# A change to a kernel

A Trainium2 kernel in raw Bass. Each change is traced through the code before it is run; then its result is given, and at the end why.

## The inputs

From the reference program:

~~~python
D_MODEL = 1024
BATCH = 1
SEQ = 2048
DEPTH = 2
DEC_BATCH = 1
DEC_SEQ = 512
PAST_LEN = 128
N_MIXERS = 2
EPS = 1e-6
N_MEM = 256
MEM_HEADS = 4
MEM_HDIM = 64
MEM_WIDTH = MEM_HEADS * MEM_HDIM
MLA_HEADS = 12
QK_NOPE = 64
QK_ROPE = 32
QK_HEAD = QK_NOPE + QK_ROPE
V_HEAD = 64
Q_LORA = 384
KV_LORA = 256
MLA_WIDTH = MLA_HEADS * V_HEAD
ROPE_BASE = 10000.0
Q_BLOCK = 128
CHUNK = 128
SG_GROUPS = 8
SG_WIDTH = 768
SG_GDIM = SG_WIDTH // SG_GROUPS
BRANCH = MLA_WIDTH + MEM_WIDTH
IN_A = Q_LORA + KV_LORA + QK_ROPE + MEM_WIDTH + BRANCH
IN_B = 2 * SG_WIDTH + MEM_WIDTH + BRANCH
N_A = (DEPTH + 1) // 2
N_B = DEPTH // 2
kernel_name = 'hybrid_mla_sgu_memory_encoder'
_drawn_inputs = setup_inputs
def setup_inputs(seed: int = 0) -> dict:
    key = jax.random.key(seed)
    ks = jax.random.split(key, 22)
    f = jnp.float32
    def nrm(k, shape, scale):
        return jax.random.normal(k, shape, f) * scale
    def gain(k, shape):
        return 1.0 + 0.02 * jax.random.normal(k, shape, f)
    return {
        'x_prompt': nrm(ks[0], (BATCH, SEQ, D_MODEL), 1.0),
        'x_sample': nrm(ks[1], (DEC_BATCH, DEC_SEQ, D_MODEL), 1.0),
        'mem_prompt': nrm(ks[2], (BATCH, N_MEM, D_MODEL), 1.0),
        'mem_sample': nrm(ks[3], (DEC_BATCH, N_MEM, D_MODEL), 1.0),
        'ln_g': gain(ks[4], (DEPTH, D_MODEL)),
        'w_in_a': nrm(ks[5], (N_A, D_MODEL, IN_A), D_MODEL ** -0.5),
        'a_qlat_g': gain(ks[6], (N_A, Q_LORA)),
        'a_kvlat_g': gain(ks[7], (N_A, KV_LORA)),
        'a_w_uq': nrm(ks[8], (N_A, Q_LORA, MLA_HEADS * QK_HEAD), Q_LORA ** -0.5),
        'a_w_ukv': nrm(ks[9], (N_A, KV_LORA, MLA_HEADS * (QK_NOPE + V_HEAD)), KV_LORA ** -0.5),
        'a_q_norm_g': gain(ks[10], (N_A, QK_HEAD)),
        'a_k_norm_g': gain(ks[11], (N_A, QK_HEAD)),
        'w_in_b': nrm(ks[12], (N_B, D_MODEL, IN_B), D_MODEL ** -0.5),
        'b_v_norm_g': gain(ks[13], (N_B, SG_WIDTH)),
        'b_w_s': nrm(ks[14], (N_B, SG_GROUPS, CHUNK, CHUNK), CHUNK ** -0.5),
        'b_bias': 1.0 + 0.1 * jax.random.normal(ks[15], (N_B, SG_GROUPS, CHUNK), f),
        'mem_norm_g': gain(ks[16], (DEPTH, D_MODEL)),
        'w_mem_kv': nrm(ks[17], (DEPTH, D_MODEL, 2 * MEM_WIDTH), D_MODEL ** -0.5),
        'mem_q_norm_g': gain(ks[18], (DEPTH, MEM_HDIM)),
        'mem_k_norm_g': gain(ks[19], (DEPTH, MEM_HDIM)),
        'w_out': nrm(ks[20], (DEPTH, BRANCH, D_MODEL), BRANCH ** -0.5),
    }
def setup_inputs(seed=0):
    import zlib
    import numpy as np
    out = dict(_drawn_inputs(seed))
    spreads = {}
    factors = {'ln_g': 4.082,
     'a_qlat_g': 8.0,
     'a_kvlat_g': 8.0,
     'a_q_norm_g': 8.0,
     'a_k_norm_g': 8.0,
     'b_v_norm_g': 8.0,
     'mem_norm_g': 8.0,
     'mem_q_norm_g': 8.0,
     'mem_k_norm_g': 8.0}
    for name, (base, spread) in spreads.items():
        noise = np.random.default_rng([zlib.crc32(name.encode()), seed]).standard_normal(out[name].shape)
        drawn = base * np.exp(spread * noise) if base else spread * noise
        out[name] = __import__('jax').numpy.asarray(drawn.astype(out[name].dtype))
    for name, factor in factors.items():
        out[name] = (out[name] * factor).astype(out[name].dtype)
    return out
~~~

## The kernel

This version passes the check below. Parts that the changes do not touch are left out, as marked.

~~~python
from contextlib import ExitStack
import numpy as np
import concourse.bass as bass
from concourse import mybir
ALU = mybir.AluOpType
ACT = mybir.ActivationFunctionType
AX = mybir.AxisListType
F32 = mybir.dt.float32
F32R = mybir.dt.float32r
P = 128
D = 1024
KD = D // P
PROMPT, SAMPLE, MEM = 2048, 512, 256
TOK = PROMPT + SAMPLE
TILES = TOK // P
PT_TILES = PROMPT // P
MEM_TILES = 2 * MEM // P
EPS = 1e-6
QL, KVL, RP, NOPE, VH, NH = 384, 256, 32, 64, 64, 12
QK = NOPE + RP
LATK = (QL + KVL) // P
MH, MHD = 4, 64
MW = MH * MHD
MIX = 768
SGG, SGD = 8, 96
BLK = 512
def f32(ap):
    return ap.bitcast(F32)
# ... lines 29 to 46 left out
    def sb(self, name, shape, dt=F32):
        return self.ctx.enter_context(self.nc.sbuf_tensor(f"{self.name}_{name}", shape, dt))
# ... lines 49 to 53 left out
def after(eng, sem, value):
    if not isinstance(value, int) or value > 0:
        eng.wait_ge(sem, value)
# ... lines 57 to 60 left out
        self.loaded = [s.sem(f"w_loaded{n}") for n in range(self.SLOTS)]
# ... lines 62 to 74 left out
        at = n % self.slots * self.width
# ... lines 76 to 88 left out
        for name, rows, n in plan.parts:
# ... lines 90 to 105 left out
    def round_hi(self, act, a=0, b=None):
        for n, (name, k, _, _) in list(enumerate(self.plan.steps))[a:b]:
            act.wait_ge(self.plan.raw.loaded[n % self.plan.slots], self.plan.value[n])
            act.copy(self.hi[name][:, k, :], self.plan.slot(n)).then_inc(self.rounded, 1)
    def take_lo(self, dve, a=0, b=None):
        for n, (name, k, _, _) in list(enumerate(self.plan.steps))[a:b]:
            dve.wait_ge(self.rounded, n + 1)
            dve.tensor_tensor(self.lo[name][:, k, :], self.plan.slot(n), f32(self.hi[name][:, k, :]),
                              ALU.subtract).then_inc(self.split, 1)
# ... lines 115 to 117 left out
def product(pe, out, a_hi, a_lo, w_hi, w_lo, first, last):
    pe.matmul(out, a_hi, w_hi, start=first, stop=False)
    pe.matmul(out, a_hi, w_lo, start=False, stop=False)
    return pe.matmul(out, a_lo, w_hi, start=False, stop=last)
# ... lines 122 to 124 left out
        self.n, self.slot, self.half, self.known = j * 2 + a, a % 2, j + a // 2, isinstance(j, int)
    def within(self, tiles):
        return not self.known or 0 <= self.n < tiles
def run_tiles(eng, drain, step, peel=2):
# ... lines 129 to 135 left out
class NormTranspose:
    SLOTS = 3
    def __init__(self, s, K, order, gains, hT, banks, used, lean=False):
        self.K, self.order, self.gains, self.hT = K, order, gains, hT
        self.N = len(order)
        self.banks, self.used, self.lean = banks, used, lean
        self.at = {i: n for n, (i, _, _) in enumerate(order)}
# ... lines 143 to 150 left out
        self.g_in, self.sq, self.eps_in, self.rstd_in, self.xs_in, self.turned, self.hi_in, self.lo_in = (
            s.sem(n) for n in ("n_gains", "n_sq", "n_eps", "n_rstd_in", "n_xs_in", "n_turned", "n_hi_in",
                               "n_lo_in"))
# ... lines 154 to 161 stand in the diff
        for tile, rows in zip(self.g, self.gains):
            sp.dma_start(tile[:], rows.broadcast_to([P, D])).then_inc(self.g_in, 16)
# ... lines 164 to 173 left out
    def square(self, act, n):
        act.wait_ge(self.x_in[n % 2], (n // 2) * 16 + 16)
        after(act, self.sq, n)
        if self.lean:
            after(act, self.turned, (n - 1) * 2)
        out = self.xs[:, n % 2, :] if self.lean else self.junk[:]
        act.activation(out, self.x[:, n % 2, :], ACT.Square, scale=float(D) ** -0.5,
                       accum_out=self.ms[:, n % 2:n % 2 + 1]).then_inc(self.sq, 1)
# ... lines 182 to 204 left out
    def round_hi(self, act, n, half):
        act.wait_ge(self.turned, n * 2 + (half + 1))
        u = n % self.slots
        if half == 0:
            after(act, self.stored[u], (n // self.slots) * 16)
            after(act, self.used, self.products_before(n - self.slots + 1))
        act.copy(self.h[:, u, 0, half * BLK:(half + 1) * BLK], self.pt[half % self.banks][:]).then_inc(self.hi_in, 1)
    def take_lo(self, dve, n, half):
        hs = slice(half * BLK, (half + 1) * BLK)
        u = n % self.slots
        dve.wait_ge(self.hi_in, n * 2 + (half + 1))
        dve.tensor_tensor(self.h[:, u, 1, hs], self.pt[half % self.banks][:], f32(self.h[:, u, 0, hs]),
                          ALU.subtract).then_inc(self.lo_in, 1)
# ... lines 218 to 221 left out
def latents(nc, K, A, plan, following, order, gains, hT, latT, kpe_all):
    QW, KW = QL, KVL + RP
    with Space(nc, "lat") as s:
# ... lines 225 to 237 left out
        norm = NormTranspose(s, K, order, gains, hT, 2, mm)
# ... lines 239 to 243 left out
        with nc.Block() as block:
            @block.sync
            def _(sp):
# ... lines 247 to 266 left out
                for u in range(2):
# ... lines 268 to 279 stand in the diff
                        product(pe, a[:, 0, 0:QW], hh, hl, w.hi["wq"][:, k], w.lo["wq"][:, k],
                                k == 0, k == KD - 1)
# ... lines 282 to 284 left out
                def turn(i):
                    pe.wait_ge(normed, i + 1)
                    after(pe, lo_in, i)
                    for k in range(LATK):
                        m = pe.transpose(pt[:, k * P:(k + 1) * P], ln[:, i % 2, k * P:(k + 1) * P], K.ident[:])
                    m.then_inc(turned, 1)
# ... lines 291 to 301 stand in the diff
            @block.scalar
# ... lines 303 to 317 left out
                def round_hi(i):
                    act.wait_ge(turned, i + 1)
                    after(act, stored[i % 2], (i // 2) * 16)
                    act.copy(st[:, i % 2, 0, :], pt[:, 0:QL + KVL]).then_inc(hi_in, 1)
# ... lines 322 to 367 left out
                def take_lo(i):
                    dve.wait_ge(hi_in, i + 1)
                    dve.tensor_tensor(st[:, i % 2, 1, :], pt[:, 0:QL + KVL], f32(st[:, i % 2, 0, :]),
                                      ALU.subtract).then_inc(lo_in, 1)
# ... lines 372 to 385 left out
def heads(nc, K, A, plan, following, latT, kpe_all, qT, kT, vS):
    G, HPG = 3, 4
    H = RP // 2
    QW, NW = NH * QK, NH * NOPE
    KB = QW // P // G
    with Space(nc, "hd") as s:
# ... lines 392 to 409 left out
        ks = s.sb("ks", [P, NH, NOPE])
# ... lines 411 to 413 left out
        stq = s.sb("stq", [QK, G, HPG, 2, P], F32R)
        stk = s.sb("stk", [P, G, 2, KB, P], F32R)
# ... lines 416 to 418 left out
        tabs, made, gains, q_mm, kv_mm, q_sq, k_sq, q_red, k_red, q_mean, k_mean, q_rstd, k_rstd = (
            s.sem(n) for n in ("tabs", "made", "gains", "q_mm", "kv_mm", "q_sq", "k_sq", "q_red", "k_red",
                               "q_mean", "k_mean", "q_rstd", "k_rstd"))
        q_sc, k_sc, k_rope, q_m, q_rope, v_hi, v_lo, q_out, k_out = (
            s.sem(n) for n in ("q_sc", "k_sc", "k_rope", "q_m", "q_rope", "v_hi", "v_lo", "q_out", "k_out"))
        q_turned, k_turned, q_hi, k_hi, q_lo, k_lo = (
            s.sem(n) for n in ("q_turned", "k_turned", "q_hi", "k_hi", "q_lo", "k_lo"))
        lat_in = [s.sem(f"lat{u}") for u in range(2)]
        v_out = [s.sem(f"v_out{u}") for u in range(2)]
        q_st = [s.sem(f"q_st{c}") for c in range(G)]
        k_st = [s.sem(f"k_st{c}") for c in range(G)]
        TABLES, K_TABLES = 4, 9
        DRAIN = 2
        with nc.Block() as block:
            @block.sync
            def _(sp):
                def load_lat(t):
                    sp.dma_start(f32(lat[:, t.slot]), latT[bass.ds(t.n, 1)].rearrange(
# ... lines 437 to 451 stand in the diff
                                 ).then_inc(v_out[t.slot], 16)
# ... lines 453 to 475 left out
                for u in range(2):
# ... lines 477 to 483 stand in the diff
                    if c == 0:
# ... lines 485 to 541 left out
                def step(j, u):
                    queries(Tile(j, u), Tile(j, u, -2))
                    keys_values(Tile(j, u), Tile(j, u, -1))
                run_tiles(pe, DRAIN, step)
            @block.scalar
            def _(act):
                w.round_hi(act)
                def copy_q(t, c):
# ... lines 550 to 552 left out
                    after(act, q_st[c], t.n * 16)
                    act.activation(stq[:, c, :, 0], pt[1 - c % 2][0:QK], ACT.Copy,
# ... lines 555 to 561 stand in the diff
                    act.copy(vst[:, t.slot, :, 1, :], kv[:, :, NOPE:]).then_inc(v_hi, 1)
                def key_square(t):
                    act.wait_ge(kv_mm, t.n + 1)
# ... lines 565 to 646 left out
                def step(j, u):
                    t = Tile(j, u)
                    query_root(t)
                    query_rope(t)
                    key_root(t)
                    key_rope(t)
                run_tiles(pool, 0, step)
            @block.vector
            def _(dve):
# ... lines 656 to 658 left out
                def low_q(t, c):
                    dve.wait_ge(q_hi, t.n * G + (c + 1))
                    dve.scalar_tensor_tensor(stq[:, c, :, 1, :], pt[1 - c % 2][0:QK], gcol[:, 0:1],
                                             f32(stq[:, c, :, 0, :]), ALU.mult, ALU.subtract
                                             ).then_inc(q_lo, 1)
# ... lines 664 to 706 left out
                def step(j, u):
# ... lines 708 to 718 left out
                    if t1.within(TILES):
# ... lines 720 to 729 stand in the diff
    COUNT = NH * PARTS
    UNITS, ADDS, PIECES = 34, 29, 68
    LEAD = 22
    def __init__(self, n):
        self.n, self.head, self.part = n, n // self.PARTS, n % self.PARTS
# ... lines 735 to 737 left out
        self.slot, self.quad, self.kv = n % 2, n % 4, self.head % 2
        self.half, self.turn = n // 2, n // 4
# ... lines 740 to 751 left out
    head, rest = g // Chunk.UNITS, g % Chunk.UNITS
# ... lines 753 to 757 left out
def max_pieces(c, t):
    at = 2 * (c.g0 + t) + Chunk.LEAD
    head, rest = at // Chunk.PIECES, at % Chunk.PIECES
    ahead = Chunk(head * Chunk.PARTS + min(rest // 16, Chunk.PARTS - 1))
    return ahead, [at - ahead.mx0, at - ahead.mx0 + 1] if ahead.exists() else []
def attention(nc, K, qT, kT, vS, omix, sums_out):
# ... lines 764 to 769 stand in the diff
        v = s.sb("v", [P, 2, TILES, VR + 1], F32R)
# ... lines 771 to 781 left out
        half = s.sb("half", [VH, BLK])
# ... lines 783 to 793 left out
        q_load = [s.sem(f"q_load{u}") for u in range(4)]
        kh_load = [s.sem(f"kh_load{u}") for u in range(2)]
        kl_load = [s.sem(f"kl_load{u}") for u in range(2)]
        v_load = [s.sem(f"v_load{u}") for u in range(2)]
        row_in = [s.sem(f"row{u}") for u in range(2)]
# ... lines 799 to 804 stand in the diff
            return c.n > 0
        def free_of_sum(c, t):
# ... lines 807 to 809 left out
            return u.sum0 + max(at, 1)
        with nc.Block() as block:
# ... lines 812 to 824 stand in the diff
                                 ).then_inc(v_load[head % 2], 16)
# ... lines 826 to 876 left out
                for u in range(2):
                    n = 48 * (Chunk.COUNT) // 2 - (16 if u == 0 else 0)
                    sp.wait_ge(o_out[u], n + (16 if u != last.slot else 0))
            @block.tensor
            def _(pe):
                def scores(c, t):
# ... lines 883 to 889 stand in the diff
                        ks = slice((c.tile0 + 2 * t + b) * P, (c.tile0 + 2 * t + b + 1) * P)
                        pe.matmul(sc[g][:, b, :], kt[:, c.kv, 0, ks], qt[:, c.quad, 0, :], start=True,
# ... lines 892 to 896 left out
                    m.then_inc(scored, 1)
# ... lines 898 to 905 stand in the diff
                                  kt[0:QK, c.kv, 0, kb * BLK:(kb + 1) * BLK], start=True,
# ... lines 907 to 1043 left out
            def _(dve):
# ... lines 1045 to 1072 left out
                def step(c):
                    for t in range(c.pairs):
                        low_of(c, t)
                        if has_before(c) and t == 1:
                            halves(before(c, 1))
                        maxima(*max_pieces(c, t))
                run_chunks(dve, step)
# ... lines 1080 to 1087 stand in the diff
    return i, (u - back) % 2, not isinstance(i, int) or 0 <= i < TILES
# ... lines 1089 to 1091 left out
        self.rows = [x[n * per * P:(n + 1) * per * P, c0:c0 + width].rearrange("(k p) n -> p k n", p=P)
                     for n in range(KD // per)]
# ... lines 1094 to 1097 left out
def gate_memory(nc, K, plan, following, g_k, g_q, hT, first_row, omix, sgT, name, sums=None, inv_s=None):
    SC = float(MHD) ** -0.5
    TB = 2
    W = TB * P
    NB, FT = TILES // TB, D // P
    PAIRS = FT // 2
    with Space(nc, name) as s:
# ... lines 1105 to 1113 left out
        M = MemoryRows(s)
        h = s.sb("h", [P, 2, TB, 2, D], F32R)
        gk = s.sb("gk", [P, 1])
        kn = s.sb("kn", [P, MW])
        g = s.sb("g", [P, 1])
        sq = s.sb("sq", [P, MW])
# ... lines 1120 to 1127 stand in the diff
        inv = s.sb("inv", [P, MH])
        up = s.sb("up", [MHD, 2 * W])
        rows = s.sb("rows", [P, 2, NH * TOK // P]) if sums is not None else None
        gate = [s.ps(f"gate{u}", [P, 2, W]) for u in range(2)]
        q_ps = s.ps("q", [P, MW])
        s_ps = s.ps("s", [P, MH, MEM])
        p_ps = s.ps("p", [P, MH * 2, P])
        ot = s.ps("ot", [P, 2 * W])
        (g_in, q_mm, squared, red, mean_in, rstd_in, normed, turned, qh, ql, scored, top_in, ntop_in, exps,
         inv_in, pn_in, p_turned, ph, plo, valued, up_in, o_in, gate_mm, sg_in, rows_in, total_in, all_inv,
         inv_out) = (s.sem(n) for n in (
# ... lines 1139 to 1152 stand in the diff
        with nc.Block() as block:
# ... lines 1154 to 1202 left out
            def _(pe):
# ... lines 1204 to 1217 left out
                def turn_memory(i):
                    pe.wait_ge(k_normed, i + 1)
                    after(pe, k_lo, 4 * i)
                    for n in range(2):
                        m = pe.transpose(t_ps[:, n, :], kn[:, n * P:(n + 1) * P], K.ident[:])
                    m.then_inc(k_turned, 1)
                def q_of(i):
# ... lines 1225 to 1228 left out
                    for k in range(KD):
                        if i == 0 and k % 4 == 0:
                            w.ready(pe, "q", k // 4)
                        ks = slice(k * P, (k + 1) * P)
# ... lines 1233 to 1272 stand in the diff
                    after(pe, plo, i)
                    for n in range(MH * 2):
                        m = pe.transpose(p_ps[:, n, :], e[:, i % 2, n // 2, (n % 2) * P:(n % 2 + 1) * P],
                                         K.ident[:])
                    m.then_inc(p_turned, 1)
                def values(b, half):
# ... lines 1279 to 1282 left out
                    for n in range(2 * half, 2 * half + 2):
                        out = ot[:, (n % 2) * W:(n % 2 + 1) * W]
                        for c in range(2):
                            vt = M.v[:, group, c, n].rearrange("p a d -> p (a d)")
# ... lines 1287 to 1292 stand in the diff
                    gates(b, 0)
                    turn_q(i)
# ... lines 1295 to 1322 stand in the diff
                for i in range(TILES):
                    pool.wait_ge(mean_in, i + 1)
                    pool.tensor_tensor(rstd[:], mean[:], K.mhalf[:, 0:MH], ALU.pow).then_inc(rstd_in, 1)
            @block.scalar
            def _(act):
                def memory_parts(i):
# ... lines 1329 to 1331 left out
                    act.activation(sq[:], a[:, 0:MW], ACT.Square, scale=float(MHD) ** -0.5
                                   ).then_inc(k_sq, 1)
                    act.copy(M.v[:, i // 2, i % 2, :, 0, :],
# ... lines 1335 to 1356 stand in the diff
                    act.activation(sq[:], q_ps[:], ACT.Square, scale=float(MHD) ** -0.5
                                   ).then_inc(squared, 1)
# ... lines 1359 to 1365 stand in the diff
                    after(act, inv_in, i)
                    for n in range(MH):
                        act.activation(e[:, i % 2, n, :], s_ps[:, n, :], ACT.Exp, bias=ntop[:, n:n + 1],
                                       scale=SC, accum_out=total[:, n:n + 1]).then_inc(exps, 1)
# ... lines 1370 to 1373 left out
                def silu(b, pair):
                    m = b * PAIRS + pair
                    act.wait_ge(gate_mm, m + 1)
                    after(act, sg_out[m % 2], 16 * (m // 2))
                    act.activation(sg[:, m % 2, :], gate[m % 2][:].rearrange("p f t -> p (f t)"), ACT.Silu
                                   ).then_inc(sg_in, 1)
                def upper(b, half):
# ... lines 1381 to 1397 stand in the diff
                    upper(b, 1)
                    silu(b, 3)
                blocks(act, step)
            @block.vector
            def _(dve):
# ... lines 1403 to 1412 left out
                def memory_scale(i):
# ... lines 1414 to 1416 left out
                    dve.tensor_tensor(kn[:].rearrange("p (h n) -> p h n", h=MH),
                                      a[:, 0:MW].rearrange("p (h n) -> p h n", h=MH),
                                      rstd[:].rearrange("p (h o) -> p h o", o=1).broadcast_to(
# ... lines 1420 to 1436 stand in the diff
                w.take_lo(dve, 8, 9)
                for i in range(1, MEM_TILES):
                    memory_parts(i)
# ... lines 1440 to 1451 stand in the diff
                                      ALU.add).then_inc(red, 1)
                    dve.wait_ge(red, i + 1)
                    dve.tensor_scalar(mean[:], mean[:], EPS, 1.0, ALU.add, ALU.mult).then_inc(mean_in, 1)
                def norm_scale(i):
                    dve.wait_ge(rstd_in, i + 1)
                    after(dve, turned, i)
                    dve.tensor_tensor(qn[:].rearrange("p (h n) -> p h n", h=MH),
                                      q_ps[:].rearrange("p (h n) -> p h n", h=MH),
# ... lines 1460 to 1468 stand in the diff
                    dve.wait_ge(top_in, i + 1)
                    after(dve, exps, i * MH)
                    dve.tensor_scalar(ntop[:], top[:], -SC, None, ALU.mult).then_inc(ntop_in, 1)
                def divide(i):
                    dve.wait_ge(exps, i * MH + MH)
                    dve.reciprocal(inv[:], total[:]).then_inc(inv_in, 1)
                    dve.wait_ge(inv_in, i + 1)
                    for n in range(MH):
                        dve.tensor_scalar(e[:, i % 2, n, :], e[:, i % 2, n, :], inv[:, n:n + 1], None,
                                          ALU.mult).then_inc(pn_in, 1)
# ... lines 1479 to 1483 left out
                def halves(b, half):
# ... lines 1485 to 1503 stand in the diff
                blocks(dve, step)
def gated_output(nc, K, plan, following, omix, sgT, rows_of, rows_to, name, inv_s=None):
    DIV = MIX // P
    with Space(nc, name) as s:
# ... lines 1508 to 1522 left out
        with nc.Block() as block:
            @block.sync
            def _(sp):
                def load_o(i):
# ... lines 1527 to 1529 left out
                    if inv_s is not None:
                        for n in range(2):
                            rows = inv_s[:, ts].rearrange("(k e) (o t) -> e o k t", e=2, o=1)[n]
# ... lines 1533 to 1540 stand in the diff
                for i in range(TILES):
# ... lines 1542 to 1567 left out
            def _(act):
                def round_og(i):
                    act.wait_ge(mixed, i + 1)
# ... lines 1571 to 1579 stand in the diff
            def _(dve):
# ... lines 1581 to 1594 left out
                def add(i):
# ... lines 1596 to 1599 left out
                    dve.tensor_tensor(y[:, u, :], acc[u][:].rearrange("p c n -> p (c n)"), x[:, u, :],
# ... lines 1601 to 1609 stand in the diff
                    if i + 1 < TILES:
# ... lines 1611 to 1613 left out
def spatial(nc, K, A, plan, following, order, gains, hT, omix):
    G2, GR = SGG // 2, SGG // 2
    with Space(nc, "sg") as s:
# ... lines 1617 to 1625 left out
        v_hi = s.sb("v_hi", [P, SGG, 2, SGD], F32R)
        v_lo = s.sb("v_lo", [P, SGG, 2, SGD], F32R)
# ... lines 1628 to 1634 left out
        norm = NormTranspose(s, K, order, gains, hT, 1, mm, lean=True)
# ... lines 1636 to 1643 left out
        with nc.Block() as block:
# ... lines 1645 to 1688 left out
                def turn(i):
                    if here(i):
                        pe.wait_ge(o_in, (i // 2 + 1) * SGG)
                        after(pe, copied, i)
                        for k in range(MIX // P):
                            m = pe.transpose(pt[:, k * P:(k + 1) * P], uo[:, i % 4, k * P:(k + 1) * P], K.ident[:])
                        m.then_inc(turned, 1)
# ... lines 1696 to 1781 left out
            def _(dve):
# ... lines 1783 to 1802 left out
                def step(i):
# ... lines 1804 to 1812 left out
                    if here(i):
# ... lines 1814 to 1822 left out
                        dve.tensor_tensor(v_lo[:, :, n, :], parts, f32(v_hi[:, :, n, :]),
                                          ALU.subtract).then_inc(vl, 1)
                tiles(dve, step)
def build(nc, A):
    def scratch(name, shape):
# ... lines 1828 to 1835 stand in the diff
    inv_s = scratch("inv_s", [NH, TOK])
# ... lines 1837 to 1920 left out
    gq, gk = np.asarray(a_q_norm_g)[0], np.asarray(a_k_norm_g)[0]
# ... lines 1922 to 1953 left out
~~~

## The check

Each version is built for the chip and then run in the instruction-level simulator with its race detector on. The run must end, and the outputs must be finite and agree with the reference within bounds. A version can fail by a data race, a semaphore race, a deadlock, NaN or inf, wrong values, a read of memory that it has not written, or a refusal by the build. The simulator fills memory that was never written with NaN and refuses most reads of bytes that still belong to an earlier tile. The race detector takes semaphore waits and drains, with what follows from them, as order. Queue order serves between TensorE's matmuls and transposes, except in the row-tile case below; on another engine it does not order a compute instruction's write after an earlier compute instruction's read, whatever the distance. It also counts as data races, when nothing orders them, two engines on one PSUM bank and 32-partition quadrant, reads included; two matmuls from different row tiles of one tiling mode into one bank and quadrant; and two Pool instructions in which different Q7 cores both read or both write the same 16 partitions, the cores being counted from each operand's start partition. A wait on an engine's compute instruction covers its earlier compute instructions. Most reads of SBUF or PSUM bytes last written under another tensor's name are refused, padding included.

## Change 1, to the kernel above

~~~diff
--- before.py
+++ after.py
@@ -154,8 +154,7 @@
         self.x_in = [s.sem(f"n_x{u}") for u in range(2)]
         self.stored = [s.sem(f"n_stored{u}") for u in range(self.slots)]
     def between(self, a, b):
-        first = self.at[a] + 1 if a >= 0 else 0
-        return range(first, self.at[b] + 1 if b in self.at else self.N) if a < TILES - 1 else ()
+        return range(self.at[b], self.at[b + 1] if b + 1 in self.at else self.N) if 0 <= b < TILES else ()
     def products_before(self, n):
         return sum(1 for i, _, _ in self.order[:max(n, 0)] if i < TILES)
     def load_gains(self, sp):
@@ -268,12 +267,14 @@
                     sp.wait_ge(stored[u], 16 * TILES // 2)
             @block.tensor
             def _(pe):
-                def products(i):
+                def products(i, beside):
                     norm.ready(pe, i)
                     after(pe, normed, i - 1)
                     after(pe, kpe_in, i - 1)
                     a = acc[i % 2]
                     for k in range(KD):
+                        if beside and k in (2, 5):
+                            norm.turn(pe, beside[0], k // 5)
                         if i == 0:
                             w.ready(pe, "wkv", k)
                         hh, hl = (norm.part(i, n, k) for n in range(2))
@@ -291,11 +292,12 @@
                 for half in range(2):
                     norm.turn(pe, 0, half)
                 def step(i):
-                    for n in norm.between(i, i + 1):
+                    ahead = list(norm.between(i, i + 1))
+                    if ahead:
                         for half in range(2):
-                            norm.turn(pe, n, half)
+                            norm.turn(pe, ahead[0], half)
                     if here(i):
-                        products(i)
+                        products(i, ahead[1:])
                     if here(i - 1):
                         turn(i - 1)
                 steps(pe, step)
@@ -437,15 +439,12 @@
                         "o p a n -> (o p) a n")).then_inc(lat_in[t.slot], 16)
                 def store_q(t, c):
                     sp.wait_ge(q_lo, t.n * G + (c + 1))
-                    sp.dma_start(qT[c * HPG:(c + 1) * HPG, :, :, bass.ds(t.half * (2 * P) + t.slot * P, P)].rearrange(
-                        "h a d t -> d (h a) t"), f32(stq[:, c]).rearrange("d h a t -> d (h a) t")
-                        ).then_inc(q_st[c], 16)
+                    sp.dma_start(qT[bass.ds(t.n, 1), c].rearrange("o d h a t -> (o d) (h a t)"),
+                                 f32(stq[:, c]).rearrange("d h a t -> d (h a t)")).then_inc(q_st[c], 16)
                 def store_k(t, c):
                     sp.wait_ge(k_lo, t.n * G + (c + 1))
-                    for a in range(2):
-                        sp.dma_start(kT[a, c * KB * P:(c + 1) * KB * P, bass.ds(t.half * (2 * P) + t.slot * P, P)
-                                        ].rearrange("(b p) t -> p b t", p=P),
-                                     f32(stk[:, c, a])).then_inc(k_st[c], 16)
+                    sp.dma_start(kT[bass.ds(t.n, 1), c].rearrange("o p a b t -> (o p) (a b t)"),
+                                 f32(stk[:, c]).rearrange("p a b t -> p (a b t)")).then_inc(k_st[c], 16)
                 def store_v(t):
                     sp.wait_ge(v_lo, t.n + 1)
                     sp.dma_start(vS[bass.ds(t.n * P, P), :], f32(vst[:, t.slot]).rearrange("p h a n -> p (h a n)")
@@ -477,7 +476,7 @@
                     sp.wait_ge(v_out[u], 16 * TILES // 2)
                 for c in range(G):
                     sp.wait_ge(q_st[c], 16 * TILES)
-                    sp.wait_ge(k_st[c], 32 * TILES)
+                    sp.wait_ge(k_st[c], 16 * TILES)
             @block.tensor
             def _(pe):
                 def turn_k(t, c):
@@ -555,7 +554,7 @@
                                    scale=gcol[:, 0:1]).then_inc(q_hi, 1)
                 def copy_k(t, c):
                     act.wait_ge(k_turned, t.n * G + (c + 1))
-                    after(act, k_st[c], t.n * 32)
+                    after(act, k_st[c], t.n * 16)
                     act.copy(stk[:, c, 0, :], pt[c % 2][:, 0:KB]).then_inc(k_hi, 1)
                 def value_hi(t):
                     after(act, v_out[t.slot], t.half * 16)
@@ -720,10 +719,9 @@
                         low_q(t1, 0)
                         key_scale(t1)
                         low_q(t1, 1)
+                        low_q(t1, 2)
                     if t.within(TILES):
                         query_scale(t)
-                    if t1.within(TILES):
-                        low_q(t1, 2)
                 run_tiles(dve, DRAIN, step)
 class Chunk:
     PARTS = TOK // BLK
@@ -764,6 +762,7 @@
     SCALE = float(QK) ** -0.5
     VL, VR = VH, 2 * VH + 33
     ROW_LO, ROW_HI = VH, 96
+    HPG, KB, QT = 4, 3, BLK // P
     with Space(nc, "at") as s:
         kt = s.sb("kt", [QK + 1, 2, 2, TOK], F32R)
         qt = s.sb("qt", [QK + 1, 4, 2, BLK], F32R)
@@ -799,6 +798,13 @@
         o_out = [s.sem(f"o_out{u}") for u in range(2)]
         def loaded(c):
             return (c.head // 2 + 1) * 16
+        def key_pieces(head):
+            first, last = head * QK, (head + 1) * QK
+            for block in range(first // P, (last - 1) // P + 1):
+                a, b = max(first, block * P), min(last, (block + 1) * P)
+                yield a - first, block, a - block * P, b - a
+        def keys_loaded(c):
+            return 16 * sum(len(list(key_pieces(n))) for n in range(c.head % 2, c.head + 1, 2))
         def stored(c):
             return c.half * 48 - (16 if c.slot == 0 else 0)
         def has_before(c):
@@ -812,13 +818,17 @@
             @block.sync
             def _(sp):
                 def load_q(c):
-                    sp.dma_start(f32(qt[0:QK, c.quad]),
-                                 qT[c.head, :, :, c.part * BLK:(c.part + 1) * BLK].rearrange("a d t -> d a t")
-                                 ).then_inc(q_load[c.quad], 16)
+                    group, at = c.head // HPG, c.head % HPG
+                    for a in range(2):
+                        sp.dma_start(f32(qt[0:QK, c.quad, a]).rearrange("d (t n) -> d t n", n=P),
+                                     qT[c.part * QT:(c.part + 1) * QT, group, :, at, a].rearrange("t d n -> d t n")
+                                     ).then_inc(q_load[c.quad], 16)
                 def load_k(head):
                     for a, sem in ((0, kh_load), (1, kl_load)):
-                        sp.dma_start(f32(kt[0:QK, head % 2, a]), kT[a, head * QK:(head + 1) * QK, :]
-                                     ).then_inc(sem[head % 2], 16)
+                        for row0, block, p0, n in key_pieces(head):
+                            sp.dma_start(f32(kt[row0:row0 + n, head % 2, a]).rearrange("d (t n) -> d t n", n=P),
+                                         kT[:, block // KB, p0:p0 + n, a, block % KB].rearrange("t p n -> p t n")
+                                         ).then_inc(sem[head % 2], 16)
                 def load_v(head):
                     sp.dma_start(f32(v[:, head % 2, :, 0:2 * VH]),
                                  vS[:, head * (2 * VH):(head + 1) * (2 * VH)].rearrange("(t p) n -> p t n", p=P)
@@ -883,7 +893,7 @@
                     if t == 0:
                         pe.wait_ge(row_in[c.slot], c.half * 64 + 64)
                         if c.part == 0:
-                            pe.wait_ge(kl_load[c.kv], loaded(c))
+                            pe.wait_ge(kl_load[c.kv], keys_loaded(c))
                     g = (c.g0 + t) % 2
                     after(pe, p_lo, c.g0 + (t - 1))
                     for b in range(2):
@@ -898,8 +908,8 @@
                 def maximum(c, pieces):
                     for n in pieces:
                         if n == 0:
-                            pe.wait_ge(q_load[c.quad], c.turn * 16 + 16)
-                            pe.wait_ge(kh_load[c.kv], loaded(c))
+                            pe.wait_ge(q_load[c.quad], c.turn * 32 + 32)
+                            pe.wait_ge(kh_load[c.kv], keys_loaded(c))
                         after(pe, mx_in, c.mx0 + (n - 1))
                         qn, kb = (n, c.part) if c.sample else (n // 4, n % 4)
                         pe.matmul(mxp[n % 2][:], qt[0:QK, c.quad, 0, qn * P:(qn + 1) * P],
@@ -1080,8 +1090,8 @@
                 halves(Chunk(Chunk.COUNT - 1))
 class MemoryRows:
     def __init__(self, s):
-        self.k_hi = s.sb("mk_hi", [P, 2, 2, 2, MEM], F32R)
-        self.k_lo = s.sb("mk_lo", [P, 2, 2, 2, MEM], F32R)
+        self.k_hi = s.sb("mk_hi", [P, 2, MH, MEM], F32R)
+        self.k_lo = s.sb("mk_lo", [P, 2, MH, MEM], F32R)
         self.v = s.sb("mv", [P, 2, 2, MH, 2, MHD], F32R)
 def tile_back(j, u, back):
     i = j * 2 + (u - back)
@@ -1120,8 +1130,7 @@
         mean = s.sb("mean", [P, MH])
         rstd = s.sb("rstd", [P, MH])
         qn = s.sb("qn", [P, MW])
-        q_hi = s.sb("qT_hi", [P, 2, P], F32R)
-        q_lo = s.sb("qT_lo", [P, 2, P], F32R)
+        q_both = s.sb("qT_both", [P, MH, P], F32R)
         top = s.sb("top", [P, MH])
         ntop = s.sb("ntop", [P, MH])
         total = s.sb("total", [P, MH])
@@ -1139,14 +1148,16 @@
              "g_in", "q_mm", "squared", "red", "mean_in", "rstd_in", "normed", "turned", "qh", "ql", "scored",
              "top_in", "ntop_in", "exps", "inv_in", "pn_in", "p_turned", "ph", "plo", "valued", "up_in",
              "o_in", "gate_mm", "sg_in", "rows_in", "total_in", "all_inv", "inv_out"))
-        kv_mm, k_sq, k_red, k_mean, k_rstd, v_hi, v_lo, k_normed, k_turned, k_hi, k_lo, zeroed = (
+        kv_mm, k_sq, k_red, k_mean, k_rstd, v_hi, v_lo, k_normed, k_turned, k_hi, k_lo = (
             s.sem(n) for n in ("kv_mm", "k_sq", "k_red", "k_mean", "k_rstd", "v_hi", "v_lo", "k_normed",
-                               "k_turned", "k_hi", "k_lo", "zeroed"))
+                               "k_turned", "k_hi", "k_lo"))
         m_in = [s.sem(f"m{i}") for i in range(MEM_TILES)]
         h_in = [s.sem(f"h{u}") for u in range(2)]
         o_out = [s.sem(f"o_out{u}") for u in range(2)]
         sg_out = [s.sem(f"sg_out{u}") for u in range(2)]
         t_ps = ot[:, 0:2 * P].rearrange("p (n t) -> p n t", n=2)
+        def half_of(c):
+            return slice(c * MHD, (c + 1) * MHD)
         def blocks(eng, step):
             for b in range(NB):
                 step(b)
@@ -1233,40 +1244,38 @@
                         m = product(pe, q_ps[:], h[:, b % 2, n, 0, ks], h[:, b % 2, n, 1, ks],
                                     Spaced.of(w.hi["q"], k, MW), Spaced.of(w.lo["q"], k, MW), k == 0, k == KD - 1)
                     m.then_inc(q_mm, 1)
-                def gates(b, f):
+                def gates(b, f, ks=range(KD)):
                     m = b * PAIRS + f // 2
-                    if f % 2 == 0:
+                    if f % 2 == 0 and ks[0] == 0:
                         after(pe, sg_in, m - 1)
                         if m < 2:
                             pe.wait_ge(v_lo, m + 3)
                             pe.wait_ge(k_normed, m + 3)
                     fs = slice(f * P, (f + 1) * P)
-                    for k in range(KD):
+                    for k in ks:
                         if b == 0 and f == 0:
                             w.ready(pe, "g", k)
-                        ks = slice(k * P, (k + 1) * P)
+                        cs = slice(k * P, (k + 1) * P)
                         last = product(pe, gate[m % 2][:, f % 2, :], w.hi["g"][:, k, fs], w.lo["g"][:, k, fs],
-                                       h[:, b % 2, :, 0, ks], h[:, b % 2, :, 1, ks], k == 0, k == KD - 1)
-                    if f % 2 == 1:
+                                       h[:, b % 2, :, 0, cs], h[:, b % 2, :, 1, cs], k == 0, k == KD - 1)
+                    if f % 2 == 1 and ks[-1] == KD - 1:
                         last.then_inc(gate_mm, 1)
                 def turn_q(i):
                     pe.wait_ge(normed, i + 1)
                     if i == 0:
                         pe.wait_ge(k_lo, 4 * MEM_TILES)
-                    after(pe, ql, i)
+                    after(pe, ql, 2 * i)
                     after(pe, o_in, 2 * (i // TB))
                     for n in range(2):
                         m = pe.transpose(t_ps[:, n, :], qn[:, n * P:(n + 1) * P], K.ident[:])
                     m.then_inc(turned, 1)
                 def scores(i):
                     group = i // PT_TILES
-                    pe.wait_ge(ql, i + 1)
+                    pe.wait_ge(ql, 2 * i + 2)
                     after(pe, exps, i * MH)
-                    for n in range(2):
-                        out = s_ps[:, 2 * n:2 * n + 2, :].rearrange("p h m -> p (h m)")
-                        kh = M.k_hi[:, group, n].rearrange("p e m -> p (e m)")
-                        kl = M.k_lo[:, group, n].rearrange("p e m -> p (e m)")
-                        m = product(pe, out, q_hi[:, n, :], q_lo[:, n, :], kh, kl, True, True)
+                    for n in range(MH):
+                        pe.matmul(s_ps[:, n, :], q_both[:, n, :], M.k_hi[:, group, n, :], start=True, stop=False)
+                        m = pe.matmul(s_ps[:, n, :], q_both[:, n, :], M.k_lo[:, group, n, :], start=False, stop=True)
                     m.then_inc(scored, 1)
                 def turn_p(i):
                     pe.wait_ge(pn_in, i * MH + MH)
@@ -1287,6 +1296,21 @@
                             pe.matmul(out, vt, p_hi[:, 2 * n + c, :], start=c == 0, stop=False)
                             m = pe.matmul(out, vt, p_lo[:, 2 * n + c, :], start=False, stop=c == 1)
                     m.then_inc(valued, 1)
+                def rest(b):
+                    i = TB * b
+                    turn_q(i + 1)
+                    gates(b, 2)
+                    gates(b, 3)
+                    scores(i + 1)
+                    turn_p(i)
+                    gates(b, 4)
+                    gates(b, 5)
+                    turn_p(i + 1)
+                    gates(b, 6)
+                    values(b, 0)
+                    gates(b, 7, range(4))
+                    values(b, 1)
+                    gates(b, 7, range(4, KD))
                 def step(b):
                     i = TB * b
                     q_of(i)
@@ -1295,28 +1319,26 @@
                     q_of(i + 1)
                     scores(i)
                     gates(b, 1)
-                    turn_q(i + 1)
-                    gates(b, 2)
-                    scores(i + 1)
-                    turn_p(i)
-                    gates(b, 3)
-                    gates(b, 4)
-                    turn_p(i + 1)
-                    gates(b, 5)
-                    values(b, 0)
-                    gates(b, 6)
-                    values(b, 1)
-                    gates(b, 7)
+                    rest(b)
                 memory_kv(0)
-                for i in range(MEM_TILES - 1):
-                    memory_kv(i + 1)
-                    turn_memory(i)
-                turn_memory(MEM_TILES - 1)
-                blocks(pe, step)
+                memory_kv(1)
+                turn_memory(0)
+                memory_kv(2)
+                turn_memory(1)
+                memory_kv(3)
+                q_of(0)
+                turn_memory(2)
+                gates(0, 0)
+                turn_memory(3)
+                q_of(1)
+                turn_q(0)
+                gates(0, 1)
+                scores(0)
+                rest(0)
+                for b in range(1, NB):
+                    step(b)
             @block.gpsimd
             def _(pool):
-                pool.memset(f32(M.k_hi[:]), 0.0).then_inc(zeroed, 1)
-                pool.memset(f32(M.k_lo[:]), 0.0).then_inc(zeroed, 1)
                 for i in range(MEM_TILES):
                     pool.wait_ge(k_mean, i + 1)
                     pool.tensor_tensor(rstd[:], mean[:], K.mhalf[:, 0:MH], ALU.pow).then_inc(k_rstd, 1)
@@ -1335,22 +1357,19 @@
                              a[:, MW:].rearrange("p (h n) -> p h n", h=MH)).then_inc(v_hi, 1)
                 def memory_rows(i):
                     act.wait_ge(k_turned, i + 1)
-                    for n in range(2):
-                        for c in range(2):
-                            act.activation(
-                                M.k_hi[c * MHD:(c + 1) * MHD, i // 2, n, c, (i % 2) * P:(i % 2 + 1) * P],
-                                t_ps[c * MHD:(c + 1) * MHD, n, :], ACT.Copy,
-                                scale=gk[c * MHD:(c + 1) * MHD, 0:1]).then_inc(k_hi, 1)
+                    cs = slice((i % 2) * P, (i % 2 + 1) * P)
+                    for c in range(2):
+                        for to in (c, 1 - c):
+                            act.activation(M.k_hi[half_of(to), i // 2, c::2, cs], t_ps[half_of(c), :, :],
+                                           ACT.Copy, scale=gk[half_of(c), 0:1]).then_inc(k_hi, 1)
                 w.round_hi(act, 0, 7)
                 act.wait_ge(g_in, 32)
-                act.wait_ge(zeroed, 2)
                 memory_parts(0)
                 w.round_hi(act, 7, 9)
                 for i in range(1, MEM_TILES):
                     memory_parts(i)
                     memory_rows(i - 1)
                     w.round_hi(act, 7 + 2 * i, 9 + 2 * i if i < MEM_TILES - 1 else None)
-                memory_rows(MEM_TILES - 1)
                 def square(i):
                     act.wait_ge(q_mm, i + 1)
                     after(act, red, i)
@@ -1359,7 +1378,9 @@
                 def q_round(i):
                     act.wait_ge(turned, i + 1)
                     after(act, scored, i)
-                    act.activation(q_hi[:], t_ps[:], ACT.Copy, scale=g[:, 0:1]).then_inc(qh, 1)
+                    for c in range(2):
+                        act.activation(q_both[half_of(c), c::2, :], t_ps[half_of(c), :, :], ACT.Copy,
+                                       scale=g[half_of(c), 0:1]).then_inc(qh, 1)
                 def exp(i):
                     act.wait_ge(ntop_in, i + 1)
                     after(act, p_turned, i - 1)
@@ -1381,17 +1402,21 @@
                     act.wait_ge(valued, 2 * b + half + 1)
                     after(act, o_in, 2 * b + half)
                     act.copy(up[:], ot[MHD:2 * MHD, :]).then_inc(up_in, 1)
+                act.wait_ge(k_red, MEM_TILES)
+                square(0)
+                memory_rows(MEM_TILES - 1)
                 def step(b):
                     i = TB * b
-                    square(i)
+                    if b > 0:
+                        square(i)
                     q_round(i)
                     square(i + 1)
                     exp(i)
+                    q_round(i + 1)
                     silu(b, 0)
-                    q_round(i + 1)
+                    silu(b, 1)
+                    exp(i + 1)
                     p_round(i)
-                    exp(i + 1)
-                    silu(b, 1)
                     p_round(i + 1)
                     silu(b, 2)
                     upper(b, 0)
@@ -1420,17 +1445,15 @@
                                           [P, MH, MHD]), ALU.mult).then_inc(k_normed, 1)
                 def memory_rows(i):
                     dve.wait_ge(k_hi, 4 * i + 4)
-                    for n in range(2):
-                        for c in range(2):
-                            ps = slice(c * MHD, (c + 1) * MHD)
-                            cs = slice((i % 2) * P, (i % 2 + 1) * P)
-                            dve.scalar_tensor_tensor(
-                                M.k_lo[ps, i // 2, n, c, cs], t_ps[ps, n, :], gk[ps, 0:1],
-                                f32(M.k_hi[ps, i // 2, n, c, cs]), ALU.mult,
-                                ALU.subtract).then_inc(k_lo, 1)
+                    cs = slice((i % 2) * P, (i % 2 + 1) * P)
+                    for c in range(2):
+                        for to in range(2):
+                            dve.scalar_tensor_tensor(M.k_lo[half_of(to), i // 2, c::2, cs], t_ps[half_of(c), :, :],
+                                                     gk[half_of(c), 0:1],
+                                                     f32(M.k_hi[half_of(c), i // 2, c::2, cs]), ALU.mult,
+                                                     ALU.subtract).then_inc(k_lo, 1)
                 w.take_lo(dve, 0, 7)
                 dve.wait_ge(g_in, 32)
-                dve.wait_ge(zeroed, 2)
                 memory_parts(0)
                 w.take_lo(dve, 7, 8)
                 memory_scale(0)
@@ -1440,12 +1463,6 @@
                     memory_rows(i - 1)
                     memory_scale(i)
                     w.take_lo(dve, 7 + 2 * i, 9 + 2 * i if i < MEM_TILES - 1 else None)
-                memory_rows(MEM_TILES - 1)
-                if sums is not None:
-                    dve.wait_ge(rows_in, 16)
-                    dve.tensor_tensor(rows[:, 0], rows[:, 0], rows[:, 1], ALU.add).then_inc(total_in, 1)
-                    dve.wait_ge(total_in, 1)
-                    dve.reciprocal(rows[:, 0], rows[:, 0]).then_inc(all_inv, 1)
                 def norm(i):
                     dve.wait_ge(squared, i + 1)
                     dve.tensor_reduce(mean[:], sq[:].rearrange("p (h n) -> p h n", h=MH), AX.X,
@@ -1460,9 +1477,11 @@
                                       rstd[:].rearrange("p (h o) -> p h o", o=1).broadcast_to(
                                           [P, MH, MHD]), ALU.mult).then_inc(normed, 1)
                 def q_low(i):
-                    dve.wait_ge(qh, i + 1)
-                    dve.scalar_tensor_tensor(q_lo[:], t_ps[:], g[:, 0:1], f32(q_hi[:]), ALU.mult,
-                                             ALU.subtract).then_inc(ql, 1)
+                    for c in range(2):
+                        dve.wait_ge(qh, 2 * i + c + 1)
+                        dve.scalar_tensor_tensor(q_both[half_of(1 - c), c::2, :], t_ps[half_of(c), :, :],
+                                                 g[half_of(c), 0:1], f32(q_both[half_of(c), c::2, :]), ALU.mult,
+                                                 ALU.subtract).then_inc(ql, 1)
                 def maximum(i):
                     dve.wait_ge(scored, i + 1)
                     dve.tensor_reduce(top[:], s_ps[:], AX.X, ALU.max).then_inc(top_in, 1)
@@ -1485,19 +1504,28 @@
                     dve.wait_ge(up_in, 2 * b + half + 1)
                     after(dve, o_out[half], b * 16)
                     dve.tensor_tensor(ost[:, half, :], ot[0:MHD, :], up[:], ALU.add).then_inc(o_in, 1)
+                norm(0)
+                norm_scale(0)
+                memory_rows(MEM_TILES - 1)
+                if sums is not None:
+                    dve.wait_ge(rows_in, 16)
+                    dve.tensor_tensor(rows[:, 0], rows[:, 0], rows[:, 1], ALU.add).then_inc(total_in, 1)
+                    dve.wait_ge(total_in, 1)
+                    dve.reciprocal(rows[:, 0], rows[:, 0]).then_inc(all_inv, 1)
                 def step(b):
                     i = TB * b
-                    norm(i)
-                    norm_scale(i)
+                    if b > 0:
+                        norm(i)
+                        norm_scale(i)
                     q_low(i)
                     norm(i + 1)
+                    norm_scale(i + 1)
                     maximum(i)
-                    norm_scale(i + 1)
+                    q_low(i + 1)
                     divide(i)
-                    q_low(i + 1)
                     maximum(i + 1)
+                    divide(i + 1)
                     p_low(i)
-                    divide(i + 1)
                     p_low(i + 1)
                     halves(b, 0)
                     halves(b, 1)
@@ -1533,8 +1561,8 @@
                             sp.dma_start(r[n * VH:(n + 1) * VH, u], rows.broadcast_to([VH, DIV, P])
                                          ).then_inc(o_in[u], 16)
                 load_o(0)
+                load_o(1)
                 w.load_rest(sp)
-                load_o(1)
                 for u in range(2):
                     sp.dma_start(x[:, u, :], rows_of(u)).then_inc(x_in[u], 16)
                 w.load_following(sp)
@@ -1571,9 +1599,9 @@
                     after(act, mm, i - 1)
                     act.copy(og[:, i % 2, 0, :], full[:]).then_inc(hi_in, 1)
                 round_og(0)
-                w.round_hi(act, 0, 4)
+                w.round_hi(act, 0, 6)
                 round_og(1)
-                w.round_hi(act, 4)
+                w.round_hi(act, 6)
                 for i in range(2, TILES):
                     round_og(i)
             @block.vector
@@ -1601,9 +1629,9 @@
                                       ALU.add).then_inc(y_in, 1)
                 gated(0)
                 low(0)
-                w.take_lo(dve, 0, 4)
+                w.take_lo(dve, 0, 6)
                 gated(1)
-                w.take_lo(dve, 4)
+                w.take_lo(dve, 6)
                 low(1)
                 add(0)
                 for i in range(1, TILES):
@@ -1828,8 +1856,8 @@
         return nc.dram_tensor(name, shape, F32, kind="Internal").ap()
     hT = scratch("hT", [TILES + 2 * MEM_TILES, P, 2, D])
     latT = scratch("latT", [TILES, P, 2, QL + KVL])
-    qT = scratch("qT", [NH, 2, QK, TOK])
-    kT = scratch("kT", [2, NH * QK, TOK])
+    qT = scratch("qT", [TILES, 3, QK, 4, 2, P])
+    kT = scratch("kT", [TILES, 3, P, 2, 3, P])
     vS = scratch("vS", [TOK, NH * 2 * VH])
     omix = scratch("omix", [D, TOK])
     sums = scratch("sums", [2, NH, TOK])
~~~

### Trace

1. Hunks in order.
- `between`: now runs from `at[b]` up to `at[b + 1]`.
- latents PE: turns `ahead[0]` first, then `beside[0]` inside `products` at k = 2 and 5.
- heads: `store_q` and `store_k` use a tile-major layout, and `k_st` counts 16 per tile instead of 32.
- heads DVE: `low_q(t1, 2)` goes ahead of `query_scale(t)`.
- attention: `key_pieces`, `keys_loaded`, and two DMAs per `load_q`.
- gate_memory: `k_hi`/`k_lo` hold each head in both halves, `q_both` replaces `q_hi`/`q_lo`, `zeroed` and its memsets go, and PE, ACT and DVE are reordered.
- gated_output: `load_o(1)` is earlier, and the weight split moves from 4 to 6.
- scratch: `qT` and `kT` get new shapes.

2. Query layout. `stq[:, c]` is [96,4,2,128] and `qT[t, c]` is [96,4,2,128], so both sides flatten to h, a, t. The load takes `qT[part*4:(part+1)*4, head//4, :, head%4, a]`, which is [4,96,128], turned to d t n. The destination row of 512 splits as 4×128. Part 4 reads tiles 16..19 of 20, which is in bounds. Two DMAs give 32 per turn, and PE waits `c.turn * 32 + 32`, the full count of both.

3. Key layout. `stk[:, c]` is [128,2,3,128] and matches `kT[t, c]`. Feature f sits in block f//128, group block//3. Head 0 takes rows 0..95, one piece. Head 1 takes block 0 rows 96..127 into 0..31 and block 1 rows 0..63 into 32..95. Head 2 takes block 1 rows 64..127 and block 2 rows 0..31. Head 3 takes block 2 rows 32..127. `keys_loaded` for head 2 is 16·(1+2) = 48, and for head 3 it is 16·(2+1) = 48. Head 11 sums all odd heads. Both `kh_load` and `kl_load` receive one increment of 16 per piece, so the counts agree.

4. Do the store counts agree? One DMA per tile and c gives 16. `copy_k` waits `t.n * 16`, and the drain waits `16 * TILES`. No 32 is left in the printed lines.

5. `low_q(t1, 2)`. Could it wait on something that `query_scale(t)` feeds? It needs `q_hi` at 3·n+3, which comes from a PE turn and an ACT copy of tile t1. The PE and ACT bodies are left out, so their order cannot be walked. It concerns the older tile, and its two siblings already stood ahead of `query_scale(t)`.

6. Memory keys. For c = 0, `0::2` is heads 0 and 2, taken from `t_ps` partitions 0..63, n = 0, 1. For c = 1 it is heads 1 and 3 from the upper half. `to` covers both halves, the groups are 0 and 1, and `cs` covers both 128-column parts. Every byte that the memset filled is now written. There are four increments per tile, as `4 * i + 4` and `4 * MEM_TILES` expect. The DVE SBUF inputs, `gk` included, start at `half_of(c)`, one quadrant.

7. Query operand. ACT puts hi in half c, and DVE puts lo in half 1−c. Multiplying over 128 rows by hi keys and then lo keys gives (qhi+qlo)(khi+klo), per head. Heads 0 and 1 share a bank of `s_ps`. Head 1's start clears the bits only after head 0's pair is complete, and the Trainium skill's PSUM page says bits are cleared, not data.

8. Is there a bank conflict in `q_round`/`q_low`? DVE c = 0 may read `t_ps` 0..63 while ACT c = 1 reads 64..127. These are different quadrants, which the same page permits. In `q_both`, ACT writes the upper half at heads 1, 3 and DVE writes the upper half at heads 0, 2, so they are disjoint. DVE c = 1 waits `2 * i + 2`. PE waits `ql` at 2i+2 before reading, and overwrites `t_ps` after 2i.

9. `inv` reuse: `divide(i + 1)` no longer follows `p_low(i)`. Does `reciprocal(inv)` race the earlier readers of `inv`? It waits for `exps` of i+1. ACT issued those after `ntop_in >= i + 2`, a DVE increment later than `divide(i)`. A wait on an engine's compute instruction covers its earlier compute instructions, so the reads are ordered. `total` is guarded by `inv_in`, and `mean` and `rstd` by `rstd_in` and `mean_in`.

10. Deadlock walk, block b.
- PE `scores(i)` needs `ql`, and DVE has run `q_low(i)`.
- `maximum(i)` feeds `exp(i)`. ACT then runs `q_round(i+1)`, whose turn follows `gates(b,1)`.
- `silu(b,1)` needs gates 2 and 3, which precede `scores(i+1)`.
- `gates(b,4)` needs `sg_in` 4b+1, and `gates(b,6)` needs 4b+2. Both silus come ahead of `exp(i+1)`.
- `turn_p(i+1)` needs `divide(i+1)` and `p_low(i)`, neither of which waits on it. `p_round(i+1)` and `p_low(i+1)` follow.

11. Prologue. `square(0)` waits `k_red` 4 before it overwrites `sq`. `gates(0,0)` waits `v_lo` and `k_normed` 3 and all g weights. DVE reaches the last `take_lo` after `memory_rows(2)`, whose turn precedes the gates. `q_of(1)` can use `norm_scale(0)`, which stands ahead of the last `memory_rows`. `turn_q(0)` waits for `k_lo` 16. No cycle appears.

12. gated_output. `gated(1)` follows `take_lo(0, 6)`, and ACT does `round_hi(0, 6)` before `round_og(1)`. With `load_o(1)` already queued ahead of `load_rest`, that load cannot sit behind weight-slot waits. This ends well.

13. `between`, traced. The old ranges run from `at[a]+1` to `at[b]`, so memory entries precede their tile. The new ones begin at tile b and take what trails it. PE turns position 0 and then `between(0,1)`, which needs `at[1] == 1`. At b = 19 the test is `20 in self.at`. If a memory entry has key 20 at an earlier place, the range is empty, tile 19 is never turned and `ready` hangs. If key 20 is absent, the range ends at `N`. `order` is built in left-out lines. `products_before` shows only that keys of 20 or above may occur. This stays open. `beside[0]` alone is turned, so at most one trailing entry is assumed.

14. Weighing. Layouts, counts, quadrants and reuse all close on printed lines. The one serious risk is the last range of `between`, a hang if key 20 is in that order. No printed line establishes it, and the fallback to `N` is written for its absence. The riskiest new access otherwise is the split read and write of `t_ps` and `q_both`, closed by `dve.wait_ge(qh, 2 * i + c + 1)`. The forecast is a pass, with a deadlock as the main alternative.

Verdict before the run: it passes the check (chance of passing: 66 in 100).

### Result

The version deadlocked.

~~~text
DeadlockException: Deadlock detected!
simulate(): machine quiescent with 5 timeline(s) still parked — deadlock:
  The program has branches, so an instruction said to be still to come may never run.
  Core 0: PE is stuck at I-1664 (EventSemaphore, just before kernel.py:119): lat_n_lo_in (Sem130) is 54 and must be >= 56. Everything found on this core that adds to it has run; DVE I-2724 (TensorTensor, kernel.py:215) is the last in program order.
  Core 0: DVE is stuck at I-2741 (EventSemaphore, just before kernel.py:366): lat_rstd (Sem115) is 19 and must be >= 20. PL I-2386 (TensorTensor, kernel.py:349) would add 1, but comes 2 instructions after I-2383, where PL is stuck.
  Core 0: PL is stuck at I-2383 (EventSemaphore, just before kernel.py:346): lat_sq (Sem113) is 38 and must be >= 40. ACT I-2145 (Activation, kernel.py:315) would add 1, but comes 1 instruction after I-2144, where ACT is stuck; 1 more instruction would add to it.
  Core 0: ACT is stuck at I-2144 (EventSemaphore, just before kernel.py:315): lat_mm (Sem112) is 19 and must be >= 20. PE I-1712 (Matmult, kernel.py:121) would add 1, but comes 48 instructions after I-1664, where PE is stuck.
  Core 0: SP is stuck at I-259 (DMACopy, kernel.py:263): lat_lo (Sem119) is 18 and must be >= 19. DVE I-2745 (TensorTensor, kernel.py:372) would add 1, but comes 3 instructions after I-2741, where DVE is stuck; 1 more instruction would add to it.
~~~

## Trying a fix

Step 13 found this fault: at b = 19, memory key 20 stands earlier in `order`, so `between` is empty. With `lat_mm` at 19, PE needs `lat_n_lo_in` 56 but has 54, meaning position 27 was never turned. Bounding the lookup by `TILES` restores that range for every caller.

~~~diff
--- before.py
+++ after.py
@@ -155,5 +155,5 @@
         self.stored = [s.sem(f"n_stored{u}") for u in range(self.slots)]
     def between(self, a, b):
-        return range(self.at[b], self.at[b + 1] if b + 1 in self.at else self.N) if 0 <= b < TILES else ()
+        return range(self.at[b], self.at[b + 1] if b + 1 < TILES else self.N) if 0 <= b < TILES else ()
     def products_before(self, n):
         return sum(1 for i, _, _ in self.order[:max(n, 0)] if i < TILES)
~~~

The last range becomes `at[19]` up to `N`, so tile 19 is turned, rounded and split. The 27 positions already finished suggest that every earlier range was complete and held at most two entries, so `beside[0]` lost none. The patch adds no semaphore and no space. What remains is a second fault in the later phases, reordered by the change and not reached in this run, or a left-out caller of `between`; a pass is likelier. Chance of passing: 86 in 100.

The patched version passed the check.

The run confirms the cause: with one bound changed the check passes, though the patched version was not run on a chip. The patch cures the fault, as the missing entry is now turned; it adds no wait and gives up no part of the change. The old and new tests can differ only at b = 19 with key 20 in the order, so the pass shows that key 20 is there. That it stands ahead of tile 19 follows from the message together with the code, since a later key 20 would have left tile 19 in the range. The list itself, and the other callers that "every caller" speaks of, stand in left-out lines. No printed line shows another place to mend.

## Why change 1 failed

The rule comes from code and message: a wait is met only by increments that some instruction makes. Before the change each range ended at `self.at[b] + 1`, just after its own tile, so the last call took in tile 19 without any lookup of key 20. A chip would hang too, since the missing instructions are in no queue (not run).

The trace in hindsight. Step 13 reached the right line and traced the right case, then left it open. Step 14 leaned towards absence: "the fallback to `N` is written for its absence". It took a fallback that looked deliberate as evidence about the keys.

The removed lines point to the order. The old `between` ended at `self.at[b] + 1` and returned `()` unless `a < TILES - 1`, so the call with a = 18 and b = 19 stopped just after tile 19. If every entry was turned by then, as the passing kernel suggests, `at[19]` was `N - 1` and any memory entry stood earlier. `products_before` filters `i < TILES`, which would be idle without memory entries. `hT` has `TILES + 2 * MEM_TILES` = 28 rows, so the natural keys are 20 to 27. Together these make an empty last range likely.

Step 14 said "No printed line establishes it". That is true of any single line, since `order` is left out, but these lines together made the hang more likely than the pass that was forecast. The patched version keeps the fallback to `N` and reaches it by comparing with `TILES`, which does not depend on the memory keys.

To carry over. When a range over a mixed order is re-anchored from "up to tile b" to "from tile b to the next", evaluate its last call with the real keys. Membership of b + 1 in a dictionary does not mean that b + 1 is the next tile if other entries are numbered from `TILES`.
